# A change to a kernel

A Trainium2 kernel in raw Bass. Each change is traced through the code before it is run; then its result is given, and at the end why.

## The inputs

From the reference program:

~~~python
D_MODEL = 1024
BATCH = 1
SEQ = 256
DEPTH = 1
PLE_DIM = 256
D_POOL = 512
POOL_WINDOWS = (2, 4, 8, 16)
N_POOL_GROUPS = len(POOL_WINDOWS)
POOL_GROUP = D_POOL // N_POOL_GROUPS
D_ATTN = D_MODEL - D_POOL
N_HEADS = 8
HEAD_DIM = D_ATTN // N_HEADS
MOBA_BLOCK = 256
MOBA_TOPK = 3
Q_CHUNK = 32
NUM_BUCKETS = 32
MAX_DISTANCE = 128
D_FF = 2816
CONV_WIDTH = 3
EPS = 1e-6
D_IN = D_POOL + 3 * D_ATTN
DEPTH_2 = 2
CONV_WIDTH_2 = 512
CONV_K = 3
SWA_HEADS = 8
SWA_KV_HEADS = 2
SWA_HEAD_DIM = 64
WINDOW = 128
SWA_BLOCK = 128
GLA_HEADS = 4
GLA_DK = 64
GLA_DV = 128
GLA_GATE_RANK = 16
GLA_GATE_TAU = 16.0
GLA_CHUNK = 64
MLA_HEADS = 4
MLA_Q_RANK = 256
MLA_KV_RANK = 128
MLA_NOPE = 64
MLA_ROPE = 32
MLA_V = 128
MLA_BLOCK = 128
ROPE_THETA = 10000.0
D_FF_2 = ((-(-8 * D_MODEL // 3) + 255) // 256) * 256
ALPHA = (2.0 * DEPTH_2) ** 0.25
BETA = (8.0 * DEPTH_2) ** -0.25
LN_EPS = 1e-5
RMS_EPS = 1e-6
N_EVEN = (DEPTH_2 + 1) // 2
N_ODD = DEPTH_2 // 2
EVEN_IN = sum(EVEN_SPLITS)
def setup_inputs(seed=0):
    out = dict(first_inputs(seed))
    for name, value in second_inputs(seed + 1).items():
        if name != "x":
            out[name + "_2"] = value
    return out
def setup_inputs(seed=0):
    import zlib
    import numpy as np
    out = dict(_drawn_inputs(seed))
    spreads = {}
    factors = {'conv_b': 3.52,
     'ev_sinks_2': 8.0,
     'od_gla_w_gate_2': 3.902,
     'od_gla_b_gate_2': 8.0,
     'od_gla_norm_g_2': 8.0,
     'od_mla_q_norm_g_2': 8.0,
     'od_mla_kv_norm_g_2': 8.0}
    for name, (base, spread) in spreads.items():
        noise = np.random.default_rng([zlib.crc32(name.encode()), seed]).standard_normal(out[name].shape)
        drawn = base * np.exp(spread * noise) if base else spread * noise
        out[name] = __import__('jax').numpy.asarray(drawn.astype(out[name].dtype))
    for name, factor in factors.items():
        out[name] = (out[name] * factor).astype(out[name].dtype)
    return out
~~~

## The kernel

This version passes the check below. Parts that the changes do not touch are left out, as marked.

~~~python
from contextlib import ExitStack
import math
import numpy as np
import concourse.bass as bass
from concourse import mybir
F32 = mybir.dt.float32
F32R = mybir.dt.float32r
U8 = mybir.dt.uint8
ALU = mybir.AluOpType
ACT = mybir.ActivationFunctionType
AX_X = mybir.AxisListType.X
P = 128
SEQ = 256
D = 1024
NCH = D // P
# ... lines 16 to 20 left out
RMS_EPS, LN_EPS = 1e-6, 1e-5
BUCKETS, MAX_DISTANCE = 32, 128
# ... lines 23 to 39 left out
def centred(u):
# ... lines 41 to 68 left out
class Chain:
    def __init__(self, eng, sem):
        self.eng, self.sem, self.count = eng, sem, Cursor()
    def done(self, ins):
        self.count.n += 1
        return ins.then_inc(self.sem, 1)
    def settle(self):
        self.eng.wait_ge(self.sem, self.count.at())
def build(nc, d, out):
    with ExitStack() as ctx:
        def sb(name, shape, dt=F32):
            return ctx.enter_context(nc.sbuf_tensor(name, shape, dt))
# ... lines 81 to 94 left out
        sq = sb("sq", [P, NCH, SEQ])
        proj = sb("proj", [P, 16, SEQ])
        vtok = sb("vtok", [P, 2, 512])
        rinv = sb("rinv", [P, 512])
        tok_var = sb("tok_var", [P, 8])
        tok_rinv = sb("tok_rinv", [P, 8])
        tok_ffn = sb("tok_ffn", [P, 2])
        row_sq = sb("row_sq", [P, 4])
        row_var = sb("row_var", [P, 2])
# ... lines 104 to 109 stand in the diff
        row_mean = sb("row_mean", [P, SLOTS])
        shift_col = sb("shift_col", [P, 4])
# ... lines 112 to 115 left out
        mean_w = sb("mean_w", [P, 3, P])
# ... lines 117 to 125 left out
        ps = ctx.enter_context(nc.psum_tensor("ps", [P, 8, 512], F32))
# ... lines 127 to 146 left out
        gained = sq[:, :, :].rearrange("p a b -> p (a b)").rearrange("p (t n) -> p t n", t=2)
        result = y[:, :, :].rearrange("p a b -> p (a b)").rearrange("p (t n) -> p t n", t=2)
        wide = bias[:, :, :].rearrange("p a b -> p (a b)")
# ... lines 150 to 153 left out
        y_tok = y[:, :, :].rearrange("p a b -> p (a b)").rearrange("p (t n) -> p t n", t=2)
        gla_o = proj[:, 12:16, :].rearrange("p (a c) t -> p a (c t)", a=2)
# ... lines 156 to 162 stand in the diff
            level_done level_kept v_copied gla_out gla_sq gla_copied gla_normed gr_done
            mla_sq mla_normed rinv_ready mla_hi mla_split rope_done mla_evac
            shift_hi x_own x_scaled x_normed x_summed x_mean x_mean_copied x_centred vop_hi vop_lo
            act_step dve_step result_ready acc_done rinv_copied out_stored""".split()
        S = {n: sem(n) for n in names}
# ... lines 168 to 174 stand in the diff
        def chunk(b, c):
            return ps[:, b, c * SEQ:c * SEQ + SEQ]
        def acc(c):
            return chunk(c // 2, c % 2)
        def pair(t, i):
            return t[:, 2 * i:2 * i + 2, :]
# ... lines 181 to 199 left out
        def _(sp):
            sp.dma_start(vec[:], d["vec"]).then_inc(S["vec_loaded"], 16)
            sp.dma_start(pair(x, 0), pair(d["x"], 0)).then_inc(x_loaded[0], 16)
            sp.dma_start(raw[:, 0, :], d["stream"][0]).then_inc(raw_loaded[0], 16)
            for i in range(1, 4):
                sp.dma_start(pair(x, i), pair(d["x"], i)).then_inc(x_loaded[i], 16)
# ... lines 206 to 227 left out
        def _(pool):
            own = Chain(pool, S["x_own"])
            def chained(ins):
                own.done(ins)
                own.settle()
            def inverse_root(i):
                n = STATISTICS[i]
                pool.wait_ge(S["var_ready"], i + 1)
                m = pool.tensor_tensor(tok_rinv[:, 0:n], tok_var[:, 0:n], minus_half[:, 0:n], ALU.pow)
                m.then_inc(S["tok_rinv_ready"], 1)
# ... lines 238 to 241 left out
                                       ).then_inc(S["row_root_ready"], 1)
            pool.memset(mean_w[:, 0, :], 1.0 / D).then_inc(S["pool_const"], 1)
# ... lines 244 to 249 stand in the diff
            inverse_root(0)
            pool.wait_ge(S["table_copied"], 1)
            pool.dma_start(scratch.ap().rearrange("h (a b) -> h a b", a=2), table).then_inc(S["table_stored"], 16)
            pool.wait_ge(S["table_stored"], 16)
            pool.dma_start(bias[:, :, P:384], bass.AP(scratch, 0, [[1, P], [384, HEADS], [1, SEQ]])
                           ).then_inc(S["bias_loaded"], 16)
            pool.dma_start(bias[:, :, 0:P], bass.AP(scratch, P, [[1, P], [384, HEADS], [1, P]])
                           ).then_inc(S["bias_loaded"], 16)
            pool.wait_ge(S["late_loaded"], 16 * len(late_consts))
            pool.tensor_copy(gmask[:], gmask_f).then_inc(S["pool_const"], 1)
# ... lines 260 to 262 left out
            def sum_x(j=None):
# ... lines 264 to 267 left out
                pool.tensor_tensor(x_sum[:, 0, :], x_sum[:, 0, :], x_sum[:, 1, :], ALU.add).then_inc(S["x_summed"], 1)
# ... lines 269 to 273 left out
            def normed_x(gain, shift, layer, scaled, j):
                pool.wait_ge(S["rinv_copied"], scaled)
                for i in range(4):
                    chunk_passed(j + 2 + i)
                    own.done(pool.tensor_tensor(pair(sq, i), pair(y, i), over(rinv[:, 0:SEQ], 2), ALU.mult))
                own.settle()
                for c in range(NCH):
                    chunk_passed(j + 6 + c)
                    pool.tensor_scalar(x[:, c, :], sq[:, c, :], vcol(gain, layer * 8 + c),
                                       vcol(shift, layer * 8 + c), ALU.mult, ALU.add).then_inc(S["x_normed"], 1)
                norms[0] += 1
                pool.wait_ge(S["x_normed"], 8 * norms[0])
# ... lines 286 to 307 stand in the diff
        @block.tensor
        def _(pe):
# ... lines 310 to 320 left out
            def first_chunks(o, p, operand, hi=op_hi, lo=op_lo):
                slots = (unit.n % SLOTS, (unit.n + 1) % SLOTS)
                for part in (((0,), (1,)) if operand == 0 else ((0, 1),)):
                    pe.wait_ge(S["split_done"], unit.at(part[-1] + 1))
                    for k in range(NCH):
                        if k % 2 == 0:
                            pe.wait_ge(S["norm_hi"], 4 * operand + k // 2 + 1)
# ... lines 328 to 332 left out
                for k in range(NCH):
                    if k % 2 == 0:
                        pe.wait_ge(S["operand_ready"], 4 * operand + k // 2 + 1)
# ... lines 336 to 340 left out
            def out_chunk(o, hi=op_hi, lo=op_lo, half=None):
                s = take()
                for k in range(NCH) if half is None else range(4 * half, 4 * half + 4):
                    w = slice(k * P, k * P + P)
                    m = three(o, w_hi[:, s, w], w_lo[:, s, w], hi[:, k, :], lo[:, k, :], k == 0, k == NCH - 1)
                if half != 0:
                    given(m)
            def row_chunk(xh, xl, first, last, half=None):
                s = take()
                for t in range(2) if half is None else (half,):
                    a, b = xh[:, t * P:t * P + P], xl[:, t * P:t * P + P]
                    for f in range(2):
# ... lines 353 to 355 left out
                        m = pe.matmul(bank(2 * t + f), b, w_hi[:, s, n], start=False, stop=last,
                                      skip_group_check=True)
# ... lines 358 to 386 left out
            def in_chunk(xh, xl, first, last, by_bank=True, half=None, base=0):
                s = take()
                for c in range(NCH) if half is None else range(4 * half, 4 * half + 4):
                    w = slice(c * P, c * P + P)
                    m = three(chunk(base + c // 2, c % 2), w_hi[:, s, w], w_lo[:, s, w], xh, xl, first and c % 2 == 0, last,
                              skip_group_check=True)
# ... lines 393 to 408 left out
            def mean_of_x(o):
# ... lines 410 to 412 left out
                pe.matmul(o, mean_w[:, 0, :], x_sum[:, 0, :], start=True, stop=True).then_inc(S["x_mean"], 1)
# ... lines 414 to 417 left out
            def token_means(b, cols):
                parts = [(col, w, src) for col, w, chunks in cols for src in chunks]
                for i, (col, w, src) in enumerate(parts):
                    src = src() if callable(src) else src
                    for t in range(2):
                        m = pe.matmul(ps[:, b, col + t:col + t + 1], src[:, t * P:t * P + P], mean_w[:, w, 0:1],
# ... lines 424 to 435 stand in the diff
                pe.wait_ge(S["tok_rinv_ready"], spreads[0])
                for i, (col, b, at) in enumerate(places):
# ... lines 438 to 444 stand in the diff
                        pe.wait_ge(S["x_centred"], 12 + c // 2 + 1)
                    for t in range(2):
                        pe.matmul(ps[:, 2 * t + c // 4, c % 4 * P:c % 4 * P + P], x[:, c, t * P:t * P + P], alpha_ident[:],
                                  start=False, stop=False, skip_group_check=True)
            def feed_forward(operand, free, scaled, shifted=True, final=False):
                hi, lo, n = (op_hi_wide, op_lo_wide, SEQ + 2) if shifted else (op_hi, op_lo, SEQ)
                def up(c):
                    out_chunk(bank(4 + 2 * c, 0, n), hi, lo)
                    out_chunk(bank(5 + 2 * c, 0, n), hi, lo)
                def down(c, j, first=False, last=False):
                    pe.wait_ge(S["h_ready"], j)
# ... lines 456 to 465 stand in the diff
                down(0, j + 1, first=True)
# ... lines 467 to 514 left out
            def pair_values(g, v):
# ... lines 516 to 521 left out
                for e in range(2):
                    m = pe.matmul(ps[rows[e], 7, 384:512], v(e, 1), t[:, e, SEQ:384], start=False, stop=True,
                                  skip_group_check=True)
# ... lines 525 to 528 left out
            def mix_filler(c, mixed, half=None):
                pe.wait_ge(S["mix_ready"], mixed)
                in_chunk(mix_hi[:, c, :], mix_lo[:, c, :], c == 0, c == 7, half=half)
            for c in range(12):
                if c >= 4:
                    pe.wait_ge(S["evac"], EV_IN + c - 3)
                if c == 0:
                    first_chunks(chunk(0, 0), chunk(1, 0), 0)
                elif c > 1:
                    out_chunk(chunk(c % 4, 0))
# ... lines 539 to 549 stand in the diff
                pair_values(p, lambda e, t: vtok[:, t, p * P + e * 64:p * P + e * 64 + 64])
            for i in range(4):
                if i == 3:
                    pe.wait_ge(S["evac"], EV_IN + 12)
                    moba_scores(0)
                token_unit(512, op_hi, op_lo, 2 * i, 2, i == 3, banks=(6, 7))
                if i == 1:
                    pe.wait_ge(S["late_loaded"], 16 * len(late_consts))
                    pe.wait_ge(S["pooled"], 1)
                    pe.wait_ge(S["evac"], EV_IN + 10)
# ... lines 560 to 564 left out
            pe.wait_ge(S["evac"], EV_IN + 14)
# ... lines 566 to 590 left out
            pe.wait_ge(S["x_ready"], 8)
# ... lines 592 to 598 left out
            for c in range(18):
                if c >= 4:
                    pe.wait_ge(S["evac"], EV_EVEN + c - 3)
# ... lines 602 to 614 left out
            pe.wait_ge(S["evac"], EV_EVEN + 17)
            swa_scores(0)
            pe.wait_ge(S["evac"], EV_EVEN + 18)
# ... lines 618 to 624 left out
            pe.wait_ge(S["evac"], EV_EVEN + 19)
# ... lines 626 to 656 left out
            def diagonal():
                pe.wait_ge(S["evac"], EV_ODD + 5)
# ... lines 659 to 680 left out
            raw_operand = (op_hi_wide, op_lo_wide)
            for c in range(10):
                if c >= 3:
                    pe.wait_ge(S["evac"], EV_ODD + c - 2)
                if c == 0:
                    pe.wait_ge(S["z_ready"], 8)
# ... lines 687 to 695 stand in the diff
                    m.then_inc(S["gate_z"], 1)
                if c > 2:
                    out_chunk(bank(c % 3, 0, SEQ + 2), *raw_operand)
# ... lines 699 to 707 left out
            pe.wait_ge(S["evac"], EV_ODD + 9)
# ... lines 709 to 718 left out
            pe.wait_ge(S["evac"], EV_ODD + 10)
# ... lines 720 to 762 left out
            def mla_values(p):
# ... lines 764 to 766 left out
                for e in range(2):
                    h = 2 * p + e
                    pe.matmul(bank(4 + e, 0, SEQ), mv[:, 0, h * P:h * P + P], t[:, e, 0:SEQ], start=True, stop=False,
                              skip_group_check=True)
                    m = pe.matmul(bank(4 + e, P, P), mv[:, 1, h * P:h * P + P], t[:, e, SEQ:384], start=False, stop=True,
                                  skip_group_check=True)
# ... lines 773 to 800 left out
        def _(act):
# ... lines 802 to 817 left out
            def step(ahead=True):
                if ahead:
                    split_hi()
                unit.n += 1
# ... lines 822 to 827 left out
                else:
                    unit_done()
# ... lines 830 to 835 stand in the diff
                    act.activation(pair(sq, b), bank2(b), ACT.Square, scale=D ** -0.5, accum_out=row_sq[:, b:b + 1]
                                   ).then_inc(S["row_sq_ready"], 1)
# ... lines 838 to 841 left out
            def operand_piece(dst, src, ready, i):
                act.wait_ge(S[ready], seen[ready] + i + 1)
                act.activation(pair(dst, i), pair(src, i), ACT.Copy).then_inc(S["norm_hi"], 1)
            def operand_hi(src, ready, gain=None):
                for i in range(4):
                    if gain is None:
                        operand_piece(mix_hi, src, ready, i)
                    else:
                        act.wait_ge(S[ready], seen[ready] + i + 1)
                        for c in (2 * i, 2 * i + 1):
                            m = act.activation(op_hi[:, c, :], src[:, c, :], ACT.Copy, scale=vcol(gain, c))
                        m.then_inc(S["norm_hi"], 1)
# ... lines 854 to 859 stand in the diff
                accs[0] += 3
                act.wait_ge(S["units_done"], unit.at(-2))
                act.activation(op_hi_wide[:, :, SEQ:], vcol(shift, layer * 8, 8).unsqueeze(2).to_broadcast([P, NCH, 2]),
                               ACT.Copy).then_inc(S["shift_hi"], 1)
                for i in range(4):
                    act.wait_ge(S["z_ready"], ln[0] * 4 + i + 1)
                    for c in (2 * i, 2 * i + 1):
                        m = act.activation(op_hi[:, c, :], y[:, c, :], ACT.Copy, scale=vcol(gain, layer * 8 + c))
# ... lines 868 to 873 stand in the diff
                act.wait_ge(S["x_mean"], n)
                act.activation(x_mean_sb, chunk(b, 0), ACT.Copy).then_inc(S["x_mean_copied"], 1)
            def copy_out(dst, src, func=ACT.Copy, scale=1.0):
                act.activation(dst, src, func, scale=scale).then_inc(S["evac"], 1)
            def pair_exp(g, sink):
# ... lines 879 to 882 left out
                for b, cols in enumerate((slice(0, P), slice(P, 384))):
                    for e in range(2):
                        i = 2 * b + e
                        m = act.activation(pair_logit[:, r, e, cols], pair_logit[:, r, e, cols], ACT.Exp,
                                           bias=pair_stat[:, r, i:i + 1], accum_out=pair_stat[:, r, 4 + i:5 + i])
# ... lines 888 to 911 left out
            def feed_forward(convolve, late=0, mean=0):
                j0 = hidden.n
# ... lines 914 to 919 stand in the diff
                    else:
                        m = act.activation(gate[:, c, :], gate_n[:, c, :], ACT.Silu, bias=shift_col[:, c:c + 1])
# ... lines 922 to 952 left out
            act.wait_ge(S["pool_const"], 1)
            own.done(act.activation(first[:], mean_w[:, 0, 0:1], ACT.Copy))
            act.wait_ge(S["vec_loaded"], 16)
            for i in range(4):
# ... lines 957 to 959 left out
                m.then_inc(S["norm_hi"], 1)
                if i == 0:
                    split_hi()
            for _ in range(3):
# ... lines 964 to 971 stand in the diff
            v_units = unit.n
            def moba_values_ready():
                act.wait_ge(S["units_done"], v_units)
                for t in range(2):
                    copy_out(vtok[:, t, :], bank(6 + t), scale=tok_rinv[:, t:t + 1])
            pair_attention(0, moba_values_ready)
            row_squares()
            scaled_row(0)
            operand_hi(x, "x_ready", gain="g_ffn_pre")
# ... lines 981 to 985 left out
            operand_hi(x, "x_ready")
            step()
            step()
            for c in range(NCH):
                step()
                unit_done()
                act.activation(sq[:, c, :], chunk(c % 4, 0), ACT.Sigmoid).then_inc(S["sig_done"], 1)
# ... lines 993 to 1010 left out
            def fade(i):
                act.wait_ge(S["span_done"], i)
                if i > 2:
                    act.wait_ge(S["faded"], i - 2)
# ... lines 1015 to 1020 stand in the diff
                    own.settle()
                    own.done(act.activation(soft, soft, ACT.Exp, scale=-1.0))
                    own.settle()
                    act.activation(soft, soft, ACT.Ln, bias=1.0).then_inc(S["softplus_done"], 1)
                if c == 4:
                    for i in range(4):
                        act.wait_ge(S["x_scaled"], i + 1)
                        for k in (2 * i, 2 * i + 1):
                            act.activation(x[:, k, :], sq[:, k, :], ACT.Identity, bias=vcol("ln_ffn_b", k),
# ... lines 1030 to 1036 left out
                if c == 7:
                    for i in range(4):
                        act.wait_ge(S["x_normed"], 8 + 2 * i + 2)
                        act.activation(pair(mix_hi, i), pair(x, i), ACT.Copy).then_inc(S["vop_hi"], 1)
                if c == 8:
                    act.wait_ge(S["evac"], EV_ODD + 8)
                    own.done(act.activation(sq[:, 4:6, :], proj[:, 0:2, :], ACT.Square))
                    act.activation(sq[:, 6, :], proj[:, 3, :], ACT.Square).then_inc(S["mla_sq"], 1)
# ... lines 1045 to 1063 left out
            act.wait_ge(S["evac"], EV_ODD + 10)
# ... lines 1065 to 1068 left out
            for a in range(2):
                act.activation(pair(sq, a), bank2(2 + a), ACT.Square).then_inc(S["gla_sq"], 1)
# ... lines 1071 to 1073 left out
            for i in range(2):
                step()
                unit_done()
                act.activation(proj[:, 10 + i, :], chunk(7 - i, 0), ACT.Silu).then_inc(S["gr_done"], 1)
# ... lines 1078 to 1105 left out
        def _(dve):
            own = Chain(dve, S["dve_step"])
            unit, split, stats, hidden, head_count, ln = (Cursor() for _ in range(6))
# ... lines 1109 to 1119 left out
            def step(ahead=True):
                if ahead:
                    split_lo()
                unit.n += 1
            def unit_done():
                dve.wait_ge(S["units_done"], unit.at())
            def chained(ins):
                own.done(ins)
                own.settle()
# ... lines 1129 to 1134 left out
            accs = [0]
            def sum_squares(half):
# ... lines 1137 to 1152 stand in the diff
            def lo_piece(i, src, hi=op_hi, lo=op_lo):
                hi_n[0] += 1
                dve.wait_ge(S["norm_hi"], hi_n[0])
                if callable(src):
                    for c in (2 * i, 2 * i + 1):
                        m = src(c)
                else:
                    m = dve.tensor_tensor(pair(lo, i), pair(src, i), fp(pair(hi, i)), ALU.subtract)
                m.then_inc(S["operand_ready"], 1)
            def post_norm(n, gain, eps, operand=None):
                def variance(t):
                    dve.wait_ge(S["row_sq_ready"], 4 * n + 2 * t + 2)
                    dve.tensor_scalar(row_var[:, t:t + 1], row_sq[:, 2 * t:2 * t + 1], row_sq[:, 2 * t + 1:2 * t + 2],
                                      eps(t), ALU.add, ALU.add).then_inc(S["row_var_ready"], 1)
# ... lines 1167 to 1176 left out
                for i in range(4):
# ... lines 1178 to 1180 left out
                    m.then_inc(S["x_ready"], 1)
# ... lines 1182 to 1192 left out
            def last_layer_norm(n):
                def piece(v, t, f):
                    return v[:, t, f * 512:f * 512 + 512]
                def variance(t):
                    dve.wait_ge(S["row_sq_ready"], 4 * n + 2 * t + 2)
                    dve.tensor_scalar(row_var[:, t:t + 1], row_sq[:, 2 * t:2 * t + 1], row_sq[:, 2 * t + 1:2 * t + 2],
                                      LN_EPS, ALU.add, ALU.add).then_inc(S["row_var_ready"], 1)
# ... lines 1200 to 1221 left out
            def layer_norm(gain, shift, layer):
# ... lines 1223 to 1229 left out
                for b in range(4):
                    acc_complete(b)
                    dve.scalar_tensor_tensor(pair(y, b), pair(x, b), ALPHA, bank2(b), ALU.mult, ALU.add
                                             ).then_inc(S["z_ready"], 1)
# ... lines 1234 to 1240 left out
            def put_mix(c, n, src, to_hi=mix_hi, to_lo=mix_lo):
                hi, lo = to_hi[:, c:c + n, :], to_lo[:, c:c + n, :]
                chained(dve.tensor_copy(hi, src))
                dve.tensor_tensor(lo, src, fp(hi), ALU.subtract).then_inc(S["mix_ready"], n)
# ... lines 1245 to 1285 left out
            def pair_mix(g, turned):
                dve.wait_ge(S["pair_summed"], g + 1)
                c = 4 + g % 4
                hi, lo = (v[:, c, :].rearrange("p (t k) -> p t k", t=2) for v in (mix_hi, mix_lo))
                src = ps[:, 6:8, 384:512][:, :, ::-1] if turned else ps[:, 6:8, 384:512]
                chained(dve.tensor_copy(hi, src))
                dve.tensor_tensor(lo, src, fp(hi), ALU.subtract).then_inc(S["mix_ready"], 1)
            def pair_attention(g, tile, turned, sink=False):
# ... lines 1294 to 1308 left out
                step()
# ... lines 1310 to 1319 stand in the diff
                dve.wait_ge(S["p_hi_done"], 1)
                dve.tensor_tensor(p_lo[:], pt[:], fp(p_hi[:]), ALU.subtract).then_inc(S["p_split"], 1)
            def feed_forward(convolve, late=0, deferred=False):
                j0 = hidden.n
                def wcol(at, j):
                    return vec[:, bass.ds(j + (VEC["conv_w"] + at), 1)] if not isinstance(j, int) else \
                        vec[:, j + VEC["conv_w"] + at:j + VEC["conv_w"] + at + 1]
# ... lines 1327 to 1337 stand in the diff
                                step(ahead=False)
                        else:
                            step(ahead=not (late and isinstance(j, int) and j == NFF - 1))
                        if part == 0:
                            unit_done()
                            g = gate_n[:, c, :]
                            if convolve:
                                chained(dve.tensor_tensor(g, chunk(4 + 2 * c, 0), rinv[:, 0:SEQ], ALU.mult))
                                chained(dve.tensor_scalar(conv[:, c, :], g, wcol(2 * NFF, j), wcol(3 * NFF, j),
                                                          ALU.mult, ALU.add))
                                chained(dve.scalar_tensor_tensor(conv[:, c, 1:], g[:, 0:SEQ - 1], wcol(NFF, j),
                                                                 conv[:, c, 1:], ALU.mult, ALU.add))
                                dve.scalar_tensor_tensor(conv[:, c, 2:], g[:, 0:SEQ - 2], wcol(0, j), conv[:, c, 2:],
                                                         ALU.mult, ALU.add).then_inc(S["conv_done"], 1)
# ... lines 1352 to 1356 left out
                    if convolve:
                        dve.wait_ge(S["gate_act"], j + (j0 + 1))
                        chained(dve.tensor_tensor(h_fp[:, c, :], gate[:, c, :], chunk(5 + 2 * c, 0), ALU.mult))
                    else:
                        chained(dve.tensor_tensor(conv[:, c, :], chunk(5 + 2 * c, 0), rinv[:, 0:SEQ], ALU.mult))
                        dve.wait_ge(S["gate_act"], j + (j0 + 1))
                        chained(dve.scalar_tensor_tensor(h_fp[:, c, :], conv[:, c, :], bank(5 + 2 * c, SEQ, 1),
                                                         gate[:, c, :], ALU.add, ALU.mult))
                    chained(dve.tensor_copy(h_hi[:, c, :], h_fp[:, c, :]))
                    dve.tensor_tensor(h_lo[:, c, :], h_fp[:, c, :], fp(h_hi[:, c, :]), ALU.subtract
# ... lines 1367 to 1375 stand in the diff
                    split_p()
                step()
# ... lines 1378 to 1380 left out
                turns, per = NFF // 2 - 3, 8 + 2 * convolve
# ... lines 1382 to 1399 left out
            for i in range(4):
                hi_n[0] += 1
                dve.wait_ge(S["norm_hi"], hi_n[0])
# ... lines 1403 to 1405 left out
                m.then_inc(S["operand_ready"], 1)
# ... lines 1407 to 1410 left out
            sum_squares(0)
            sum_squares(1)
# ... lines 1413 to 1424 stand in the diff
                                           (proj[:, c, :], chunk(c % 4, 0), rinv[:, 0:SEQ]))
                    dve.scalar_tensor_tensor(q_out[:, :, ::-1], q_in, DH ** -0.5, q_rinv, ALU.mult, ALU.mult
                                             ).then_inc(S["evac"], 1)
                elif c < 12:
                    unit_done()
                    dve.tensor_tensor(u_pad[:, c, 16:] if c < 4 else proj[:, c, :], chunk(c % 4, 0), rinv[:, 0:SEQ],
# ... lines 1431 to 1436 stand in the diff
                if c == 6:
                    chained(dve.tensor_tensor(pad_b[:, 2:4, 4:n], pad_c[:, 2:4, 4:n], pad_c[:, 2:4, 0:n - 4], ALU.add))
                    chained(dve.tensor_tensor(pad_c[:, 3, 8:n], pad_b[:, 3, 8:n], pad_b[:, 3, 0:n - 8], ALU.add))
                if c == 7:
                    sums = [pad_b, pad_c, pad_b, pad_c]
                    for g in range(4):
                        own.done(dve.scalar_tensor_tensor(proj[:, g, :], sums[g][:, g, 16:], 0.5 ** (g + 1),
                                                          u_pad[:, g, 16:], ALU.mult, ALU.subtract))
                    own.settle()
# ... lines 1446 to 1450 left out
                if c == 14:
                    dve.wait_ge(S["pool_mixed"], 1)
                    for g in range(4):
                        src = chunk(g // 2, g % 2)
# ... lines 1455 to 1466 left out
            for c in range(NCH):
# ... lines 1468 to 1471 left out
                if c % 2:
                    m.then_inc(S["x_ready"], 1)
# ... lines 1474 to 1476 left out
            for c in range(18):
                step()
                if c == 12:
                    dve.wait_ge(S["evac"], EV_EVEN + 12)
# ... lines 1481 to 1531 left out
            turned_k = y[lo_q, 0:3, :]
# ... lines 1533 to 1543 stand in the diff
                    chained(dve.tensor_tensor(dst, chunk(b, 0), rinv[:, 0:SEQ], ALU.mult))
                    m = dve.tensor_scalar(dst, dst, bank(b, SEQ, 1), 0.125 if c in (1, 2) else 1.0, ALU.add, ALU.mult)
                    if c == 0:
                        chained(m)
                        m = dve.memset(proj[32:33, 2, :], 1.0)
                else:
                    own.done(dve.tensor_tensor(dst, chunk(b, 0), rinv[:, 0:SEQ], ALU.mult))
                    m = dve.tensor_copy(shift_col[:, c - 8:c - 7], bank(b, SEQ, 1))
                m.then_inc(S["evac"], 1)
# ... lines 1553 to 1570 left out
                if c == 8:
                    own.done(dve.tensor_tensor(turned_k[:, 0, :], proj[lo_q, 2, :], cos, ALU.mult))
                    chained(dve.tensor_tensor(turned_k[:, 1, :], proj[hi_q, 2, :], sin, ALU.mult))
                    chained(dve.tensor_tensor(turned_k[:, 2, :], turned_k[:, 0, :], turned_k[:, 1, :], ALU.add))
                    own.done(dve.tensor_copy(mk[lo_q, :, :], over(turned_k[:, 2, :], 4)))
            step()
            hand_statistic(1, RMS_EPS)
            faded_pair(6)
# ... lines 1579 to 1585 stand in the diff
                own.done(dve.scalar_tensor_tensor(y[:, j, :], proj[:, j, :], vcol("q_g", j), rinv[:, 0:SEQ],
                                                  ALU.mult, ALU.mult))
            dve.scalar_tensor_tensor(y[:, 2, :], proj[:, 3, :], vcol("kv_g", 0), rinv[:, SEQ:512],
# ... lines 1589 to 1609 left out
            own.settle()
            dve.tensor_tensor(mq[lo_q, :, :], mq[lo_q, :, :], turned, ALU.add).then_inc(S["rope_done"], 1)
            step()
            hand_statistic(4, RMS_EPS)
            step()
            def gla_gate(a):
                dve.wait_ge(S["gr_done"], 2 + 2 * a)
# ... lines 1617 to 1623 stand in the diff
                                         ).then_inc(S["gla_normed"], 1)
            dve.wait_ge(S["gla_normed"], 2)
# ... lines 1626 to 1705 left out
def constants():
# ... lines 1707 to 1709 left out
    half = BUCKETS // 2
# ... lines 1711 to 1766 left out
~~~

## The check

Each version is built for the chip and then run in the instruction-level simulator with its race detector on. The run must end, and the outputs must be finite and agree with the reference within bounds. A version can fail by a data race, a semaphore race, a deadlock, NaN or inf, wrong values, a read of memory that it has not written, or a refusal by the build. The simulator fills memory that was never written with NaN and refuses most reads of bytes that still belong to an earlier tile.

## Change 1, to the kernel above

~~~diff
--- before.py
+++ after.py
@@ -104,6 +104,8 @@
         row_root = sb("row_root", [P, 2])
         first = sb("first", [P, 1])
         minus_half = sb("minus_half", [P, 8])
+        eps_col = sb("eps_col", [P, 2])
+        root_warm = sb("root_warm", [P, 1])
         bias = sb("bias", [P, HEADS, 384])
         pair_stat = sb("pair_stat", [P, 2, 16])
         work = sb("work", [P, 17, SEQ])
@@ -156,7 +158,7 @@
         names = """vec_loaded consts_loaded late_loaded pool_const table_ready table_copied table_stored bias_loaded
             pair_scored pair_read pair_shift pair_exp pair_scaled pair_turned pair_copied pair_summed v_turned
             split_hi_done split_done units_done sq_ready sq_summed mean_done
-            stat_done var_ready tok_rinv_ready spread_done x_ready norm_hi operand_ready z_ready centred evac
+            stat_done square_mean_done std_ready var_ready tok_rinv_ready spread_done x_ready norm_hi operand_ready z_ready centred evac
             row_sq_ready row_var_ready alpha_ready last_loaded row_root_ready rows_dve rows_act rows_turned
             pooled pool_mixed mix_ready conv_done gate_act h_ready scaled
             p_hi_done p_split sig_done gate_z softplus_done gate_summed span_done fade faded faded_cleared
@@ -168,7 +170,7 @@
         raw_loaded = [sem(f"raw_loaded_{s}") for s in range(SLOTS)]
         EV_IN, EV_EVEN, EV_ODD = 0, 14, 14 + 19
         x_loaded = [sem(f"x_loaded_{i}") for i in range(4)]
-        STATISTICS = (2, 2, 2, 2, 4, 8, 2)
+        STATISTICS = (2, 4, 8)
         x_mean_sb = x_sum[:, 1, :]
         def bank(b, a=0, n=512):
             return ps[:, b, a:a + n]
@@ -244,6 +246,8 @@
             pool.memset(mean_w[:, 1, :], 1.0 / 256).then_inc(S["pool_const"], 1)
             pool.memset(mean_w[:, 2, :], 1.0 / 128).then_inc(S["pool_const"], 1)
             pool.memset(minus_half[:], -0.5).then_inc(S["pool_const"], 1)
+            pool.memset(eps_col[:, 0:1], RMS_EPS).then_inc(S["pool_const"], 1)
+            pool.memset(eps_col[:, 1:2], LN_EPS).then_inc(S["pool_const"], 1)
             pool.memset(pad_b[:, :, 0:16], 0.0).then_inc(S["pool_const"], 1)
             pool.memset(pad_c[:, :, 0:16], 0.0).then_inc(S["pool_const"], 1)
             pool.memset(u_pad[:, :, 0:16], 0.0).then_inc(S["pool_const"], 1)
@@ -286,22 +290,18 @@
                 sum_x(j + 14)
             norms = [0]
             row_roots(0)
-            inverse_root(1)
             row_roots(1)
             pool.wait_ge(S["operand_ready"], 16)
             sum_x()
             centre_x(1)
-            inverse_root(2)
             normed_x("ln_mix_g", "ln_mix_b", 0, 2, NFF)
             centre_x(2)
             pool.memset(faded[0], 0.0).then_inc(S["faded_cleared"], 1)
-            inverse_root(3)
             norms[0] += 1
-            inverse_root(4)
+            inverse_root(1)
             pool.wait_ge(S["vop_lo"], 4)
             centre_x(3)
-            inverse_root(5)
-            inverse_root(6)
+            inverse_root(2)
             normed_x("ln_mix_g", "ln_mix_b", 1, 4, 2 * NFF)
             centre_x(4)
             row_roots(2)
@@ -424,12 +424,10 @@
                                       start=i + t == 0, stop=i + 1 == len(parts), skip_group_check=True)
                 m.then_inc(S["stat_done"], 1)
             def square_mean(b):
-                def src(c):
-                    if c % 4 == 0:
-                        sums[0] += 1
-                        pe.wait_ge(S["sq_summed"], sums[0])
-                    return sq[:, c, :]
-                token_means(b, [(0, 0, [lambda c=c: src(c) for c in (0, 1, 4)])])
+                sums[0] += 1
+                pe.wait_ge(S["sq_summed"], sums[0])
+                pe.matmul(chunk(b, 0), mean_w[:, 0, :], sq[:, 0, :], start=True, stop=True, skip_group_check=True
+                          ).then_inc(S["square_mean_done"], 1)
             sums = [0]
             def spread(places):
                 spreads[0] += 1
@@ -438,7 +436,7 @@
                     m = pe.matmul(bank(b, at, P), tok_rinv[:, col:col + 1].to_broadcast([P, P]), ident[:],
                                   start=True, stop=True)
                 m.then_inc(S["spread_done"], 1)
-            spreads = [0]
+            spreads = [1]
             def add_residual():
                 for c in range(NCH):
                     if c % 2 == 0:
@@ -456,10 +454,11 @@
                     (in_chunk if shifted and not final else row_chunk)(h_hi[:, c, :], h_lo[:, c, :], first, last)
                 j = hidden.n
                 first_chunks(bank(4, 0, n), bank(5, 0, n), operand, hi, lo)
+                out_chunk(bank(6, 0, n), hi, lo, half=0)
                 pe.wait_ge(S[free[0]], free[1])
                 square_mean(0)
-                out_chunk(bank(6, 0, n), hi, lo, half=0)
-                spread([(0, 0, SEQ), (1, 0, SEQ + P)])
+                if not shifted:
+                    token_means(1, [(0, 0, [sq[:, 0, :]])])
                 out_chunk(bank(6, 0, n), hi, lo, half=1)
                 out_chunk(bank(7, 0, n), hi, lo)
                 pe.wait_ge(S["rinv_copied"], scaled)
@@ -539,11 +538,10 @@
                 if c == 0:
                     pe.wait_ge(S["pool_const"], 4)
                     square_mean(6)
+                    token_means(5, [(0, 0, [sq[:, 0, :]])])
                     pe.wait_ge(S["consts_loaded"], 16 * len(consts))
                     pe.matmul(ps[0:HEADS, 7, 0:384], rel[:], strip, start=True, stop=True
                               ).then_inc(S["table_ready"], 1)
-                if c == 2:
-                    spread([(0, 6, SEQ), (1, 6, SEQ + P)])
             def moba_scores(p):
                 pair_scores(p, lambda e: proj[e * 64:e * 64 + 64, 4 + p, :], lambda e: proj[e * 64:e * 64 + 64, 8 + p, :])
             def moba_values(p):
@@ -687,9 +685,7 @@
                     first_chunks(bank(0, 0, SEQ + 2), bank(1, 0, SEQ + 2), 5, *raw_operand)
                     square_mean(6)
                 if c == 2:
-                    out_chunk(bank(2, 0, SEQ + 2), *raw_operand, half=0)
-                    spread([(0, 6, SEQ), (1, 6, SEQ + P)])
-                    out_chunk(bank(2, 0, SEQ + 2), *raw_operand, half=1)
+                    out_chunk(bank(2, 0, SEQ + 2), *raw_operand)
                 if c == 3:
                     for t in range(2):
                         m = pe.matmul(bank(7, t * SEQ, SEQ), proj[0:33, 2, t * P:t * P + P], w_gate[:, 0:256], start=True, stop=True)
@@ -830,6 +826,14 @@
             accs = [0]
             def squares(i, src):
                 act.activation(pair(sq, i), src, ACT.Square).then_inc(S["sq_ready"], 1)
+            def load_root():
+                act.activation(root_warm[:], eps_col[:, 0:1], ACT.Sqrt)
+            def take_root(b, eps):
+                roots[0] += 1
+                act.wait_ge(S["square_mean_done"], roots[0])
+                act.activation(rinv[:, SEQ:512], chunk(b, 0), ACT.Sqrt, bias=eps_col[:, eps:eps + 1]
+                               ).then_inc(S["std_ready"], 1)
+            roots = [0]
             def row_squares():
                 for b in range(4):
                     acc_complete(b)
@@ -854,6 +858,7 @@
                 if gain is not None:
                     for i in range(4):
                         squares(i, pair(src, i))
+                    load_root()
                 seen[ready] += 4
             seen = {"x_ready": 0}
             def normed_operand(gain, shift, layer):
@@ -868,6 +873,7 @@
                     m.then_inc(S["norm_hi"], 1)
                 for i in range(4):
                     squares(i, pair(y, i))
+                load_root()
                 ln[0] += 1
             ln = [0]
             def copy_mean(n, b=6):
@@ -914,6 +920,8 @@
                 def hidden_chunk(c, j):
                     for part in range(2):
                         step(ahead=not (late and isinstance(j, int) and j == NFF - 1))
+                        if part == 0 and isinstance(j, int) and j == 0:
+                            take_root(0, 0 if convolve else 1)
                     act.wait_ge(S["conv_done"], j + (j0 + 1))
                     if convolve:
                         m = act.activation(gate[:, c, :], conv[:, c, :], ACT.Gelu_apprx_tanh)
@@ -964,8 +972,12 @@
                 split_hi()
             for i in range(4):
                 squares(i, pair(x, i))
+            act.wait_ge(S["pool_const"], 6)
+            load_root()
             for c in range(16):
                 step()
+                if c == 0:
+                    take_root(6, 0)
                 if c == 6:
                     for name, ap in late_consts:
                         act.dma_start(ap, d[name]).then_inc(S["late_loaded"], 16)
@@ -1015,6 +1027,8 @@
                 act.activation(gee[:, i % 2, :], bank(6 + i % 2), ACT.Exp, scale=1.0 / GLA_TAU).then_inc(S["fade"], 1)
             for c in range(10):
                 step()
+                if c == 0:
+                    take_root(6, 1)
                 if c == 3:
                     act.wait_ge(S["gate_z"], 1)
                     own.done(act.activation(soft, bank(7), ACT.Abs))
@@ -1137,16 +1151,16 @@
                 i = 2 * half
                 sq_seen[0] += 2
                 dve.wait_ge(S["sq_ready"], sq_seen[0])
-                m = dve.tensor_tensor(pair(sq, i), pair(sq, i), pair(sq, i + 1), ALU.add)
+                own.done(dve.tensor_tensor(pair(sq, i), pair(sq, i), pair(sq, i + 1), ALU.add))
                 if half:
-                    chained(m)
-                    m = dve.tensor_tensor(sq[:, 4, :], sq[:, 4, :], sq[:, 5, :], ALU.add)
-                m.then_inc(S["sq_summed"], 1)
+                    own.settle()
+                    chained(dve.tensor_tensor(pair(sq, 0), pair(sq, 0), pair(sq, 2), ALU.add))
+                    dve.tensor_tensor(sq[:, 0, :], sq[:, 0, :], sq[:, 1, :], ALU.add).then_inc(S["sq_summed"], 1)
             sq_seen = [0]
             def hand_statistic(b, eps):
                 n = STATISTICS[stats.n]
                 stats.n += 1
-                dve.wait_ge(S["stat_done"], stats.n)
+                dve.wait_ge(S["stat_done"], stats.n + (stats.n > 1))
                 if stats.n > 1:
                     dve.wait_ge(S["tok_rinv_ready"], stats.n - 1)
                 dve.tensor_scalar(tok_var[:, 0:n], bank(b, 0, n), eps, None, ALU.add).then_inc(S["var_ready"], 1)
@@ -1310,10 +1324,10 @@
                 pair_mix(g + 3, turned)
                 step()
                 step()
-            def copy_rinv(b):
+            def invert_root():
                 rinvs[0] += 1
-                dve.wait_ge(S["spread_done"], stats.n)
-                dve.tensor_copy(rinv[:, 0:SEQ], chunk(b, 1)).then_inc(S["rinv_copied"], 1)
+                dve.wait_ge(S["std_ready"], rinvs[0] + 1)
+                dve.reciprocal(rinv[:, 0:SEQ], rinv[:, SEQ:512]).then_inc(S["rinv_copied"], 1)
                 dve.wait_ge(S["rinv_copied"], rinvs[0])
             rinvs = [0]
             def split_p():
@@ -1327,11 +1341,11 @@
                 def hidden_chunk(c, j):
                     begins = isinstance(j, int) and j == 0
                     if begins:
-                        eps = RMS_EPS if convolve else LN_EPS
-                        hand_statistic(0, eps)
-                        dve.wait_ge(S["tok_rinv_ready"], stats.n)
                         step()
-                        copy_rinv(0)
+                        invert_root()
+                        if convolve:
+                            dve.wait_ge(S["stat_done"], 2)
+                            dve.tensor_scalar(tok_ffn[:], bank(1, 0, 2), RMS_EPS, RMS_EPS, ALU.add, ALU.mult)
                     for part in range(2):
                         if begins:
                             if part:
@@ -1367,9 +1381,6 @@
                                       ).then_inc(S["h_ready"], 1)
                     if begins:
                         split_lo()
-                        if convolve:
-                            dve.wait_ge(S["var_ready"], stats.n)
-                            own.done(dve.tensor_scalar(tok_ffn[:], tok_var[:, 0:2], eps, None, ALU.mult))
                 hidden_chunk(0, 0)
                 hidden_chunk(1, 1)
                 if convolve:
@@ -1413,12 +1424,12 @@
             for c in range(16):
                 step()
                 if c == 0:
-                    hand_statistic(6, RMS_EPS)
+                    hand_statistic(5, RMS_EPS)
                     dve.wait_ge(S["table_ready"], 1)
                     dve.tensor_copy(table, ps[0:HEADS, 7, 0:384].rearrange("h (a b) -> h a b", a=2)
                                     ).then_inc(S["table_copied"], 1)
-                    dve.wait_ge(S["spread_done"], 1)
-                    chained(dve.tensor_copy(rinv[:, 0:SEQ], chunk(6, 1)))
+                    dve.wait_ge(S["std_ready"], 1)
+                    chained(dve.reciprocal(rinv[:, 0:SEQ], rinv[:, SEQ:512]))
                 if 4 <= c < 8:
                     unit_done()
                     q_out, q_in, q_rinv = (v.rearrange("p (t k) -> p t k", t=2) for v in
@@ -1431,6 +1442,7 @@
                                       ALU.mult).then_inc(S["evac"], 1)
                 if c == 5:
                     dve.wait_ge(S["evac"], EV_IN + 4)
+                    dve.wait_ge(S["pool_const"], 9)
                     n = 16 + SEQ
                     chained(dve.tensor_tensor(pad_b[:, :, 1:n], u_pad[:, :, 1:n], u_pad[:, :, 0:n - 1], ALU.add))
                     chained(dve.tensor_tensor(pad_c[:, 1:4, 2:n], pad_b[:, 1:4, 2:n], pad_b[:, 1:4, 0:n - 2], ALU.add))
@@ -1533,11 +1545,8 @@
             places = (2, 6, 7, 4, 5, 0, 1, 3, 8, 9)
             for c in range(10):
                 if c == 0:
-                    hand_statistic(6, LN_EPS)
-                    dve.wait_ge(S["tok_rinv_ready"], stats.n)
-                step()
-                if c == 0:
-                    copy_rinv(6)
+                    invert_root()
+                step()
                 unit_done()
                 dst, b = proj[:, places[c], :], c % 3
                 if c < 8:
@@ -1579,7 +1588,7 @@
             keep(5)
             step()
             faded_pair(7)
-            dve.wait_ge(S["spread_done"], stats.n)
+            dve.wait_ge(S["spread_done"], stats.n - 1)
             dve.tensor_copy(rinv[:], bank(1)).then_inc(S["rinv_ready"], 1)
             dve.wait_ge(S["rinv_ready"], 1)
             for j in range(2):
@@ -1617,7 +1626,7 @@
                 o, gr = gla_o[:, a, :], proj[:, 8 + 2 * a:10 + 2 * a, :].rearrange("p c t -> p (c t)")
                 chained(dve.tensor_tensor(o, o, gr, ALU.mult))
                 put_mix(2 * a, 2, o.rearrange("p (c t) -> p c t", c=2), op_hi, op_lo)
-            dve.wait_ge(S["spread_done"], stats.n)
+            dve.wait_ge(S["spread_done"], stats.n - 1)
             dve.wait_ge(S["gla_copied"], 1)
             for a in range(2):
                 dve.scalar_tensor_tensor(gla_o[:, a, :], gla_o[:, a, :], vcol("gla_g", 0), bank(2 + a), ALU.mult, ALU.mult
~~~

### Trace

1. Hunks in order.
- `eps_col` [P,2] and `root_warm` [P,1] are added, 12 bytes per partition.
- Semaphores `square_mean_done` and `std_ready` are added.
- `STATISTICS` shrinks from seven entries to `(2, 4, 8)`.
- Pool gets two memsets that increment `pool_const`. Four `inverse_root` calls go, and two are renumbered.
- PE `square_mean` becomes one matmul of `sq[:, 0, :]` into `chunk(b, 0)`. `spreads` starts at 1.
- PE feed-forward puts unit 2's first half (bank 6) before the free wait. `token_means` goes to bank 1 when not shifted.
- PE input loop: bank 5 holds the token statistic, and the spread is gone. The odd loop loses its spread.
- ACT gets `load_root` and `take_root`, called in three places.
- DVE `sum_squares` folds to `sq[:, 0, :]`. `hand_statistic` and the `spread_done` waits are recounted, `copy_rinv` becomes `invert_root`, `tok_ffn` reads bank 1, and c == 5 waits for `pool_const` 9.

2. Is the fold complete? Half 0 gives chunks 0,1 += 2,3. Half 1 gives 4,5 += 6,7, settles, then `pair(sq, 0)` += `pair(sq, 2)` (chunks 4,5), chained, then chunk 0 += chunk 1. All eight chunks are summed and `sq_summed` rises once per norm. PE's `sums[0] += 1` now also runs once per `square_mean`, so values 1 to 5 match.

3. Are the values right? `mean_w[:, 0, :]` is 1/D everywhere, so every partition of `chunk(b, 0)` holds the mean square per token. ACT takes Sqrt with bias `eps_col`, and DVE the reciprocal. Index 0 is RMS_EPS (input and convolving feed-forward), index 1 LN_EPS (the others). The old `tok_ffn` was eps * (ms + eps); the new `ALU.add, ALU.mult` pair gives the same. The Trainium skill's ScalarE page lists Sqrt as a table function with an [P,1] bias allowed, and PSUM in with SBUF out is legal.

4. Counts.
- `take_root` runs five times: input, convolving FFN, FFN, odd, FFN. `invert_root` waits `rinvs[0] + 1` = 2, 3, 4, 5; the input case waits 1.
- `rinv_copied` still reaches 1 to 4, so the `scaled` arguments 2 and 4 keep their meaning.
- `stat_done`: bank 5 makes 1, convolving FFN 2, MLA 3, GLA 4. `hand_statistic` waits 1, 2+1 = 3, 3+1 = 4.
- `spread` waits `tok_rinv_ready` 2 and 3. Pool supplies 1, 2, 3 from roots 0, 1, 2 with n = 2, 4, 8. DVE waits `spread_done` 1, then 2.

5. `pool_const`: three `mean_w` memsets, `minus_half` 4, eps 5 and 6, `pad_b` 7, `pad_c` 8, `u_pad` 9, `gmask` 10. PE's 4 still means `minus_half` and before; ACT's 6 covers both eps columns; DVE's 9 covers the pads, whose old order came through the removed spread. A wait on 8 for `gmask` in the omitted lines would now be early, but none is printed.

6. Deadlock at the input? PE: `first_chunks`, then `square_mean(6)`. ACT: one step, then `take_root(6, 0)`; the step's split can wait at most on the early units, which need no root. DVE steps before its statistic, and ACT's split precedes its root. No cycle. In the odd loop DVE inverts before its step, while PE needs only units already split ahead; the old `hand_statistic` stood before that step too.

7. Deadlock in the feed-forward? PE now needs unit 2 split before `square_mean(0)`. The old PE needed it before the spread, while ACT and DVE did not depend on that. ACT runs four `split_hi` ahead at the start and steps once before `take_root`; DVE steps before `invert_root`. Unit 2 is ready without the root. For the convolving case DVE waits `stat_done` 2, which PE issues right after `square_mean`. Closed.

8. Bank 6 is now written before `pe.wait_ge(S[free[0]], free[1])` and before `sq_summed`. Could an older reader remain? The value of `free` is left out. `first_chunks` comes first and waits `operand_ready` for all four pieces, so DVE and ACT work issued before the operand, attention evacuation included, is behind PE. No printed later reader remains.

9. Bank 1: DVE reads it for `tok_ffn` after raising `rinv_copied`, and PE waits on `rinv_copied` before `down(0, ...)`. Could `down(0, ...)` overwrite it? `down` first waits `h_ready`, raised by a later DVE instruction behind several settles; ScalarE and VectorE queues are strict FIFO per the Trainium skill's PSUM page. The read is done. Bank 0 is read by ACT before `std_ready`, hence before `rinv_copied`.

10. `rinv[:, SEQ:512]`: ACT overwrites it after `square_mean_done`, behind DVE's `sum_squares`, which follows DVE's earlier reads and the MLA copy. Pool's reads of the lower half in `normed_x` feed, through its own settle, the `x` that the next norm uses, so DVE's rewrite stays behind them. `normed_x` overwrites `sq` after `rinv_copied`, which follows the PE read.

11. Removed waits: who now orders `tok_rinv` for ACT's `scale=tok_rinv[:, t:t + 1]` on `vtok`? Formerly PE's input spread waited `tok_rinv_ready` 1 and ACT waited `units_done`. No printed replacement wait exists. Pool issues the root before `table_stored` and both bias loads, and pair 0 needs the bias before its exponent. Whether ACT runs the callback after that exponent, in `pair_attention`, is left out. Pool's DMA issue alone is not a completion claim either. The gap stays open but unproven.

12. `tok_ffn` loses `own.done`; its reader waits `row_sq_ready`, long after later DVE completions. `root_warm` is written by ACT only and never read.

13. Weighing: counts, values and progress all close. The riskiest access is ACT's `tok_rinv` read of step 11; a fault there would be a data race, possible rather than certain. For bank 1, `pe.wait_ge(S["h_ready"], j)` closes the new read. The `pool_const` 9 wait shows that one lost order was restored. A pass is the likelier forecast, with a data race as the alternative.

Verdict before the run: it passes the check (chance of passing: 64 in 100).

### Result

The version failed with a data race.

~~~text
RaceCondition: Single-core race (core 0)
READ(tok_rinv) without proper synchronization with prior op WRITE(tok_rinv) which is Pool instruction #15, but this READ is only synchronized with Pool instructions through #13.
Prior Instruction I-154 :  PL TensorTensor wait:S[var_ready]>=1 out=[dt.float32@tok_rinv_set:[[8, 128], [1, 2]]] in=[dt.float32@tok_var_set:[[8, 128], [1, 2]], dt.float32@minus_half_set:[[8, 128], [1, 2]]] op=AluOpType.pow  update:S[tok_rinv_ready]++1
Current Instruction I-4659 : ACT Activation wait:S[units_done]>=16 out=[dt.float32@vtok_set:[[1024, 128], [1, 512]]] in=[dt.float32@ps_set+3072:[[4096, 128], [1, 512]], 0, dt.float32@tok_rinv_set:[[8, 128], [1, 1]], 0] func=ActivationFunctionType.Copy  update:S[evac]++1
~~~

## Trying a fix

Step 11 left this gap open. The message's READ is `scale=tok_rinv[:, t:t + 1]` on ACT. Its `units_done` 16 no longer carries `tok_rinv_ready` 1, because the input spread is gone; Pool is covered through #13, and the root is #15. ACT must count that root itself, beside the read.

~~~diff
--- before.py
+++ after.py
@@ -984,4 +984,5 @@
             v_units = unit.n
             def moba_values_ready():
+                act.wait_ge(S["tok_rinv_ready"], 1)
                 act.wait_ge(S["units_done"], v_units)
                 for t in range(2):
~~~

Root 0 raises `tok_rinv_ready` to 1 on its own completion, so the wait orders both `vtok` copies. Pool's later increments follow the counted one, so the count cannot race. The root needs only DVE's c == 0 statistic, already behind ACT's sixteen units, so no cycle is expected. The remaining risk is a hidden later fault: a left-out `pool_const` wait for `gmask`, or bank 6 written before the free wait. Chance of passing: 77 in 100.

The patched version passed the check.

The pass confirms the cause: the wait counts Pool's own increment for the root, so the patch cures the fault, and the run met neither a deadlock nor either of the forecast's two hidden risks. The patched version was not run on a chip. Nothing the change set out to do is given up: the spread stays removed, and ACT alone gains one wait.

## Why change 1 failed

The rule is the Trainium skill's: engines run in parallel, synchronise only through semaphores, and unsynced access to the same memory is a real hazard.

Before the change, PE's wait in `spread` at `c == 2` put its later units after the `pow`, so `units_done` carried that order to ACT. With that call removed and `spreads` starting at 1, PE's first such wait is for 2, and it comes later.

Whether a chip would read the scale before Pool has written it was not run.

The trace in hindsight. Step 11 named the write, the read and the lost path, then closed with "The gap stays open but unproven", and step 13 forecast a pass. It let the left-out body of `pair_attention` stand as a possible protection.

The printed lines weighed the other way. The callback waits only for `units_done`. The step itself had noted that issuing the bias DMAs after the root shows no completion, so the bias route was no ground for a pass. No remaining printed wait asks for `tok_rinv_ready` 1 before this read: DVE's `if stats.n > 1` skips its first statistic, and PE's first spread waits for 2.

Step 13 also drew comfort from the `pool_const` 9 wait as a lost order restored. That wait covers the pads, whose memsets precede the root on Pool, and says nothing of `tok_rinv`. The recounts in step 4 hold. Step 7's "ACT and DVE did not depend on that" is right only for the splitting of unit 2: the old `copy_rinv` on DVE waited for `spread_done`, which PE raised after that unit's first half. This did not decide the result. The patched version passed with one wait added, so the run showed no second fault.

To carry over. When a change removes a wait by which one engine passed on another engine's completion, list every later access to that result that was ordered only through the removed wait, and require for each a wait, kept or added, that implies the producer's increment.
